# A change to a kernel

A Trainium2 kernel in Tile for eight cores. Each change is traced through the code before it is run; then its result is given, and at the end why.

## The inputs

From the reference program:

~~~python
D_MODEL = 1024
BATCH = 1
SEQ = 256
DEPTH = 1
GRID_W = 64
CTX_LEN = 256
DA_HEADS = 4
DA_QK_DIM = 64
DA_V_DIM = 2 * DA_QK_DIM
DA_WIDTH = DA_HEADS * DA_V_DIM
Q_BLOCK = 128
ROPE_THETA = 10000.0
ROPE_FREQS = DA_QK_DIM // 4
HY_WIDTH = D_MODEL // 2
HY_EMB_DIM = 33
HY_BANDS = (HY_EMB_DIM - 1) // 2
HY_FILTER_WIDTH = 64
HY_DECAY_TARGET = 1e-2
HY_FAST_DECAY = 0.3
HY_SLOW_DECAY = 1.5
N_EXPERTS = 32
TOP_K = 4
D_FF_EXPERT = D_MODEL
SWIGLU_LIMIT = 7.0
SWIGLU_ALPHA = 1.702
EXPERT_BLOCK = 256
EPS = 1e-6
Q_COLS = DA_HEADS * 2 * DA_QK_DIM
K_COLS = DA_HEADS * 2 * DA_QK_DIM
V_COLS = DA_WIDTH
HY_COLS = 3 * HY_WIDTH
GATE_COLS = 2 * D_MODEL
IN_COLS = Q_COLS + K_COLS + V_COLS + HY_COLS + GATE_COLS
IN_SPLITS = (Q_COLS, Q_COLS + K_COLS, Q_COLS + K_COLS + V_COLS, Q_COLS + K_COLS + V_COLS + HY_COLS)
kernel_name = "hybrid_diffattn_hyena_moe_dit_block"
~~~

The reference program's inputs, by name, type and shape, before any split over the cores:

~~~text
x: bfloat16 [1, 256, 1024]
c: bfloat16 [1, 1024]
ctx: bfloat16 [1, 256, 1024]
c_ctx: bfloat16 [1024]
ada_w: bfloat16 [1, 1024, 6144]
ada_b: bfloat16 [1, 6144]
norm1_g: bfloat16 [1, 1024]
norm2_g: bfloat16 [1, 1024]
w_in: bfloat16 [1, 1024, 5120]
b_in: bfloat16 [1, 5120]
q_norm_g: bfloat16 [1, 64]
k_norm_g: bfloat16 [1, 64]
lambda_q1: bfloat16 [1, 64]
lambda_k1: bfloat16 [1, 64]
lambda_q2: bfloat16 [1, 64]
lambda_k2: bfloat16 [1, 64]
subln_g: bfloat16 [1, 128]
conv_w: bfloat16 [1, 3, 1536]
conv_b: bfloat16 [1, 1536]
filt_w1: bfloat16 [1, 33, 64]
filt_b1: bfloat16 [1, 64]
filt_w2: bfloat16 [1, 64, 64]
filt_b2: bfloat16 [1, 64]
filt_w3: bfloat16 [1, 64, 64]
filt_b3: bfloat16 [1, 64]
filt_w4: bfloat16 [1, 64, 1024]
filt_freq: bfloat16 [1, 64]
hyena_bias: bfloat16 [1, 512]
w_up_a: bfloat16 [1, 512, 1024]
w_up_b: bfloat16 [1, 512, 1024]
w_out: bfloat16 [1, 1024, 1024]
router_w: bfloat16 [1, 1024, 32]
router_b: bfloat16 [1, 32]
exp_w1: bfloat16 [1, 32, 1024, 2048]
exp_b1: bfloat16 [1, 32, 2048]
exp_w2: bfloat16 [1, 32, 1024, 1024]
exp_b2: bfloat16 [1, 32, 1024]
~~~

## The kernel

This version passes the check below. Parts that the changes do not touch are left out, as marked.

~~~python
import math
from contextlib import ExitStack
import numpy as np
import concourse.bass as bass
import concourse.tile as tile
from concourse import mybir
F32 = mybir.dt.float32
BF = mybir.dt.bfloat16
ACT = mybir.ActivationFunctionType
OP = mybir.AluOpType
AX = mybir.AxisListType
RG = [list(range(8))]
C8 = ("core_a", "core_b", "hbm")
EPS = 1e-6
CAP = 64
DEPTH = 4
CHUNKS = [(0, 512), (512, 512)]
WBUFS = 5
WBUFS2 = 3
def input_shard_spec():
    return {
        "c": (None, C8),
        "c_ctx": (C8,),
        "ada_w": (None, C8, None),
        "w_up_a": (None, None, C8),
        "w_up_b": (None, None, C8),
        "w_out": (None, C8, None),
        "exp_w1": (None, C8, None, None),
        "exp_b1": (None, C8, None),
        "exp_w2": (None, C8, None, None),
        "exp_b2": (None, C8, None),
    }
def _bf(a):
    import ml_dtypes
    return np.ascontiguousarray(a, dtype=np.float32).astype(ml_dtypes.bfloat16)
def _const_rope():
    p = np.arange(128)
    freqs = 10000.0 ** (-np.arange(16) / 16.0)
    t = np.arange(256)
    pos = np.where(((p % 64) // 32 == 0)[:, None], (t // 64)[None, :], (t % 64)[None, :])
    ang = pos * freqs[p % 16][:, None]
    return np.concatenate([np.cos(ang), np.sin(ang)], 1).astype(np.float32)
def _const_bf():
    p = np.arange(128)
    upper = (p[:, None] < p[None, :]).astype(float)
    iota = np.tile(np.arange(CAP)[None, :], (128, 1))
    sel16 = (p[:, None] % 16 == np.arange(16)[None, :]).astype(float)
    s = np.arange(256)
    w = 2 * math.pi * (s[None, :] + 0.5) / 512.0
    ang = s[:, None] * w
    tabs = []
    for m in (np.cos(ang), np.sin(ang), np.cos(ang).T, np.sin(ang).T):
        tabs.append(m.reshape(2, 128, 256).transpose(1, 0, 2).reshape(128, 512))
    sel4 = np.zeros((128, 256))
    for e in range(4):
        sel4[e, e * 64 : (e + 1) * 64] = 1.0
    blk = (p[:, None] // 64 == p[None, :] // 64).astype(float)
    perm = np.zeros((128, 128))
    for m in range(128):
        if (m % 32) < 16:
            perm[m + 16, m] = -1.0
        else:
            perm[m - 16, m] = 1.0
    return _bf(np.concatenate([upper, iota, sel16, sel4, blk, perm] + tabs, 1))
def _const_filter():
    L = 256
    t = np.linspace(0.0, 1.0, L)[:, None]
    w = 2.0 * math.pi * np.arange(L)[:, None] / L
    f = np.linspace(1e-4, 15, 16)
    z = np.concatenate([t, np.cos(f * w), -np.sin(f * w)], axis=-1)
    zt = np.ascontiguousarray(z.T).astype(np.float32)
    deltas = np.abs(np.linspace(math.log(1e-2) / 1.5, math.log(1e-2) / 0.3, 512))
    decay = np.exp(-t * deltas).astype(np.float32)
    return zt, decay
def kernel(tc, ins, outs):
    nc = tc.nc
    V, S, G, T = nc.vector, nc.scalar, nc.gpsimd, nc.tensor
    out = outs[0]
    zt_np, decay_np = _const_filter()
    ident_d = nc.inline_tensor(_bf(np.eye(128)), name="constident")
    zt_d = nc.inline_tensor(zt_np, name="constzt")
    cf_d = nc.inline_tensor(_const_rope(), name="constrope")
    cb_d = nc.inline_tensor(_const_bf(), name="constb")
    decay_d = nc.inline_tensor(decay_np, name="constdecay")
    pid_v = nc.vector.partition_id()
    pid_g = nc.gpsimd.partition_id()
    pid_t = nc.tensor.partition_id()
    stack = ExitStack()
    persist = stack.enter_context(tc.sbuf_pool(name="persist", bufs=1))
    wp = stack.enter_context(tc.sbuf_pool(name="wp", bufs=WBUFS))
    psp = stack.enter_context(tc.psum_pool(name="ps", bufs=8))
    def ps(shape, dt=F32):
        return psp.tile(shape, dt, tag="ps", name="ps")
    def order(later, *earlier, cls=mybir.DependencyClass.NoSync):
        for e in earlier:
            tc.add_manual_dep(
                later.ins,
                e.ins.name,
                mybir.DependencyInfo(cls, mybir.DependencyReason.DATA),
                reason="engine order",
            )
        return later
    bulk = []
    def bulk_piece(o, i):
        d = nc.sync.dma_start(out=o, in_=i)
        if len(bulk) >= DEPTH:
            tc.add_manual_dep(
                d.ins,
                bulk[-DEPTH].ins.name,
                mybir.DependencyInfo(mybir.DependencyClass.Sync, mybir.DependencyReason.DATA),
                reason="bulk loads leave room for exchanges",
            )
        bulk.append(d)
    slots = [wp] * WBUFS
    w1t = {}
    w2t = {}
    def load_w1(e, hf):
        t = slots.pop(0).tile([128, 8, 1024], BF, tag="w", name=f"w1_{e}_{hf}")
        for k in range(8):
            bulk_piece(t[:, k, :], ins["exp_w1"][0, e, k * 128 : (k + 1) * 128, hf * 1024 : (hf + 1) * 1024])
        w1t[e, hf] = t
    def load_w2_pair():
        ts = [slots.pop(0).tile([128, 8, 1024], BF, tag="w", name=f"w2_{e}") for e in (2, 3)]
        for lo, w in CHUNKS:
            kk_ = 1024 // w
            for k in range(0, 8, kk_):
                for j in range(2):
                    src = ins["exp_w2"][0, 2 + j, k * 128 : (k + kk_) * 128, lo : lo + w]
                    bulk_piece(ts[j][:, k : k + kk_, lo : lo + w], src.rearrange("(k p) n -> p k n", p=128))
        w2t[2], w2t[3] = ts
    def load_w2(e):
        t = slots.pop(0).tile([128, 8, 1024], BF, tag="w", name=f"w2_{e}")
        for k in range(8):
            bulk_piece(t[:, k, :], ins["exp_w2"][0, e, k * 128 : (k + 1) * 128, :])
        w2t[e] = t
    loads = [lambda e=e, h=h: load_w1(e, h) for e in (0, 1) for h in (0, 1)]
    loads += [lambda: load_w2(0), lambda: load_w2(1)]
    loads += [lambda e=e, h=h: load_w1(e, h) for e in (2, 3) for h in (0, 1)]
    loads += [load_w2_pair]
    next_load = [0]
    def load_more():
        if next_load[0] < len(loads):
            loads[next_load[0]]()
            next_load[0] += 1
    identb = persist.tile([128, 128], BF, name="identb")[:]
    cb = persist.tile([128, 720], BF, name="cb")
    upper = cb[:, 0:128]
    iota = cb[:, 128:192]
    sel16 = cb[:, 192:208]
    sel4 = cb[:, 208:464]
    onesb = persist.tile([128, 128], BF, name="onesb")[:]
    onesf = persist.tile([128, 128], F32, name="onesf")
    identf = persist.tile([128, 128], F32, name="identf")
    epsc = persist.tile([128, 1], F32, name="epsc")
    negh = persist.tile([128, 1], F32, name="negh")
    A2 = persist.tile([128, 8], F32, name="A2")
    sh2 = persist.tile([128, 8], F32, name="sh2")
    g1h = persist.tile([128, 8], F32, name="g1h")
    g2h = persist.tile([128, 8], F32, name="g2h")
    wrA = persist.tile([128, 8, 32], F32, name="wrA")
    lb = persist.tile([32, 32], F32, name="lb")
    xw = persist.tile([128, 8, 32], F32, name="xw")
    xwb = persist.tile([128, 8, 2, 2, 16], BF, name="xwb")
    uTb = persist.tile([128, 8, 32], BF, name="uTb")
    sq2 = persist.tile([128, 8, 32], F32, name="sq2")
    hs = persist.tile([32, 1024], BF, name="hs")
    H = persist.tile([128, 2, 1024], BF, tag="H", name="H")
    Wg = persist.tile([128, 2, 4], F32, name="Wg")
    early_cm = tc.sbuf_pool(name="early", bufs=1)
    E = early_cm.__enter__()
    def tiny(o, i):
        nc.sync.dma_start(out=o, in_=i)
    vec = E.tile([128, 2, 128], BF, name="vec")
    V.memset(vec[:], 0.0)
    ccol = E.tile([128, 2], BF, name="ccol")
    adaw0 = E.tile([128, 2048], BF, tag="a0", name="adaw0")
    zt = E.tile([33, 256], F32, tag="u", name="zt")
    nc.scalar.dma_start(out=ccol[:, 0:1], in_=ins["c"].rearrange("o p -> p o"))
    nc.scalar.dma_start(out=ccol[:, 1:2], in_=ins["c_ctx"].rearrange("(p o) -> p o", o=1))
    for i in range(2):
        bulk_piece(adaw0[:, i * 1024 : (i + 1) * 1024], ins["ada_w"][0, :, i * 1024 : (i + 1) * 1024])
    nc.scalar.dma_start(out=identb, in_=ident_d[:, :])
    q = nc.gpsimd
    q.dma_start(out=vec[88:89, 0, 0:64], in_=ins["filt_b1"][:, :])
    q.dma_start(out=vec[89:90, 0, 0:64], in_=ins["filt_b2"][:, :])
    q.dma_start(out=vec[90:91, 0, 0:64], in_=ins["filt_b3"][:, :])
    q.dma_start(out=vec[91:92, 0, 0:64], in_=ins["filt_freq"][:, :])
    q.dma_start(out=vec[0:48, 0, :], in_=ins["ada_b"].rearrange("o (m p) -> (o m) p", p=128))
    q.dma_start(out=vec[48:56, 0, :], in_=ins["norm1_g"].rearrange("o (m p) -> (o m) p", p=128))
    X4 = E.tile([128, 4, 1024], BF, tag="X", name="X4")
    fw1b = E.tile([33, 64], BF, name="fw1b")
    fwb = E.tile([64, 2, 64], BF, name="fwb")
    for i in range(4):
        bulk_piece(X4[:, i, :], (ins["x"], ins["ctx"])[i // 2][0, (i % 2) * 128 : (i % 2 + 1) * 128, :])
        if i == 0:
            tiny(fw1b[:], ins["filt_w1"][0])
            tiny(zt[:], zt_d[:, :])
    pid_s = nc.sync.partition_id()
    WI = ins["w_in"]
    BI = ins["b_in"]
    hd_s = (pid_s // 2) * 128
    wqkv = E.tile([128, 3, 8, 128], BF, tag="wqkv", name="wqkv")
    fw4b = E.tile([64, 2, 64], BF, name="fw4b")
    cf = E.tile([128, 512], F32, name="cf")
    adaw1 = E.tile([128, 4096], BF, name="adaw1")
    decay = E.tile([128, 2, 64], F32, name="decay")
    why = E.tile([128, 3, 8, 64], BF, tag="why", name="why")
    cdft = E.tile([128, 4, 2, 256], BF, tag="cdft", name="cdft")
    tinies = [(fwb[:, 0, :], ins["filt_w2"][0]), (fwb[:, 1, :], ins["filt_w3"][0])]
    tinies.append((vec[62:65, 1, :], BI.rearrange("o (m p) -> (o m) p", p=512)[0:3, bass.ds(hd_s, 128)]))
    tinies.append((vec[61:62, 1, 0:64], ins["hyena_bias"][:, bass.ds(pid_s * 64, 64)]))
    tinies.append((vec[73:76, 1, 0:64], BI.rearrange("o (m p) -> (o m) p", p=512)[3:6, bass.ds(pid_s * 64, 64)]))
    tinies.append((vec[76:85, 1, 0:64], ins["conv_w"].rearrange("o t (s c) -> (o t s) c", c=512)[:, bass.ds(pid_s * 64, 64)]))
    tinies.append((vec[85:88, 1, 0:64], ins["conv_b"].rearrange("o (s c) -> (o s) c", c=512)[:, bass.ds(pid_s * 64, 64)]))
    tinies.append((vec[56:58, 1, :], BI.rearrange("o (m p) -> (o m) p", p=1024)[3:5, bass.ds(pid_s * 128, 128)]))
    tinies.append((fw4b[:], ins["filt_w4"][0].rearrange("k (s c) -> k s c", s=2)[:, :, bass.ds(pid_s * 64, 64)]))
    tinies.append((decay[:], decay_d[:, bass.ds(pid_s * 64, 64)].rearrange("(a p) c -> p a c", p=128)))
    def big(o, i):
        bulk_piece(o, i)
        if tinies:
            tiny(*tinies.pop(0))
    def ld_qkv(i):
        for h in range(2):
            big(
                wqkv[:, i, 4 * h : 4 * h + 4, :],
                WI[0, 512 * h : 512 * h + 512, bass.ds(hd_s + 512 * i, 128)].rearrange("(k p) n -> p k n", p=128),
            )
# ... lines 228 to 240 left out
    ET = mybir.EngineType
# ... lines 242 to 248 left out
    selv = E.tile([128, 128], BF, name="selv")
    V.memset(selv[:], 0.0)
    V.memset(selv[64:65, :], 1.0)
    rbz = E.tile([128, 32], BF, name="rbz")
    V.memset(rbz[:], 0.0)
    hzz = E.tile([64, 2, 3, 258], F32, name="hzz")
# ... lines 255 to 258 left out
    cfl = E.tile([128, 2], F32, name="cfl")
    cth = E.tile([128, 2], F32, name="cth")
    chl = E.tile([128, 2, 2], BF, name="chl")
# ... lines 262 to 269 left out
    adar = [
        E.tile([128, 8, 32], F32, name="adar0"),
        E.tile([128, 8, 64], F32, name="adar1"),
    ]
    adas = [E.tile([128, n, 2], F32, name=f"adas{n}") for n in adan]
    def ada_part(i):
        n = adan[i]
        adp = ps([128, n, 4])
        for m in range(n):
            T.matmul(adp[:, m, :], lhsT=adaw[i][:, m * 128 : (m + 1) * 128], rhs=chl[:].rearrange("p a b -> p (a b)"), start=True, stop=True)
        adah = E.tile([128, n, 2], F32, name=f"adah{n}")
        V.tensor_copy(adah[:], adp[:, :, 0:2])
        V.tensor_tensor(adas[i][:], adah[:], adp[:, :, 2:4], op=OP.add)
    def ada_exchange(i):
        with tc.collective(replica_groups=RG, shared_outs=[adar[i][:]], sems=1) as cc:
            (r0,) = cc.sems
            inc = cc.remote_dma_broadcast_einops(adar[i][:], adas[i][:].rearrange("p a b -> p (a b)"), remote_sem=r0, repeat="R p f -> S p R f")
            cc.wait_inc(r0, inc, acquire=[adar[i][:]])
# ... lines 288 to 296 left out
    fw1 = E.tile([33, 64], F32, name="fw1")
    fwf = E.tile([64, 2, 64], F32, name="fwf")
    fw4 = E.tile([64, 128], F32, name="fw4")
    frt = E.tile([64, 1], F32, name="frt")
    bfr = E.tile([64, 3], F32, name="bfr")
    hid = E.tile([64, 256], F32, tag="sqc", name="hid")
    arg = E.tile([64, 256], F32, tag="tmpx", name="arg")
    rnd = E.tile([64, 256], F32, tag="rawc", name="rnd")
    MAGIC = 12582912.0
    fps = [None] * 3
    def f_mm(l):
        fps[l] = ps([64, 256])
        if l == 0:
            T.matmul(fps[l][:], lhsT=fw1[:], rhs=zt[:], start=True, stop=True)
        else:
            T.matmul(fps[l][:], lhsT=fwf[:, l - 1, :], rhs=hid[:], start=True, stop=True)
    def f_id(l):
        S.activation(arg[:], fps[l][:], ACT.Identity, scale=frt[:], bias=bfr[:, l : l + 1])
    def f_red(l):
        V.tensor_scalar(rnd[:], arg[:], MAGIC, MAGIC, op0=OP.add, op1=OP.subtract)
        V.tensor_tensor(arg[:], arg[:], rnd[:], op=OP.subtract)
    def f_sin(l):
        S.activation(hid[:], arg[:], ACT.Sin, scale=6.28318)
    ss = E.tile([128, 4], F32, name="ss")
    rs = E.tile([128, 4], F32, name="rs")
    rB = E.tile([128, 512], F32, name="rB")
    junk = E.tile([128, 2, 1024], BF, tag="tw", bufs=3, name="junk")
    sqa = lambda i: S.activation(junk[:, 0], X4[:, i, :], ACT.Square, accum_out=ss[:, i : i + 1])
    xTb = E.tile([128, 8, 512], BF, name="xTb")
    tps = []
    def x_t(k):
        tp = ps([128, 512], BF)
        for i in range(4):
            T.transpose(tp[:, i * 128 : (i + 1) * 128], X4[:, i, k * 128 : (k + 1) * 128], identb)
        tps.append(tp)
    ev = lambda k, c: c(xTb[:, k, :], tps[k][:])
    vtA = E.tile([128, 128], F32, name="vtA")
    vps = ps([128, 128], BF)
    ad0 = E.tile([128, 16, 2], F32, name="ad0")
    A1 = E.tile([128, 8, 2], F32, name="A1")
    shl = E.tile([128, 8, 4], BF, name="shl")
    wq2 = E.tile([128, 2, 8, 128], BF, tag="a0", name="wq2")
    def product(i, g, eng):
        tw = E.tile([128, 8, 128], F32, tag="tw", bufs=3, name="tw")
        eng.tensor_tensor(tw[:], wqkv[:, i], A1[:, :, g : g + 1].broadcast_to([128, 8, 128]), op=OP.mult)
        return tw
# ... lines 343 to 373 left out
    wk2 = E.tile([128, 2, 2, 8, 128], BF, tag="X", name="wk2")
# ... lines 375 to 381 left out
    dr = E.tile([128, 4, 128], F32, tag="kn", name="dr")
# ... lines 383 to 400 left out
    def proj8(o, w, rhs_of, hl):
        for k in range(8):
            T.matmul(o, lhsT=w[:, k, :], rhs=rhs_of(k), start=(hl == 0 and k == 0), stop=(hl == 1 and k == 7))
# ... lines 404 to 416 left out
    vtB = E.tile([128, 128], F32, name="vtB")
# ... lines 418 to 424 left out
    wg = E.tile([128, 2, 8, 128], BF, name="wg")
# ... lines 426 to 431 left out
    wub = E.tile([64, 8, 128], BF, name="wub")
    bulk_piece(wub[:], ins["w_up_b"][0].rearrange("(r c) d -> c r d", c=64))
    wua = E.tile([128, 4, 128], BF, name="wua")
    bulk_piece(wua[:], ins["w_up_a"][0].rearrange("(h e) d -> e h d", e=128))
    wout = E.tile([128, 1024], BF, name="wout")
    bulk_piece(wout[:], ins["w_out"][0])
    wr = E.tile([128, 8, 32], BF, name="wr")
# ... lines 439 to 442 left out
    xm = [E.tile([128, 256], BF, name=f"xm{k}") for k in range(8)]
    def modulated(k):
        xn = E.tile([128, 256], F32, tag="xn", bufs=3, name="xn")
        G.tensor_tensor(xn[:], xTb[:, k, 0:256], rB[:, 0:256], op=OP.mult)
        S.activation(xm[k][:], xn[:], ACT.Identity, scale=A1[:, k, 0:1], bias=ad0[:, k, 0:1])
    for k in range(3):
        modulated(k)
    blkf = E.tile([128, 128], F32, name="blkf")
    V.tensor_copy(blkf[:], cb[:, 464:592])
    permf = E.tile([128, 128], F32, name="permf")
    V.tensor_copy(permf[:], cb[:, 592:720])
    shh = E.tile([128, 2, 2], F32, name="shh")
    shb = E.tile([128, 2, 2], F32, name="shb")
# ... lines 456 to 459 left out
    kn = E.tile([128, 512], F32, tag="kn", name="kn")
    qf = E.tile([128, 128], F32, name="qf")
# ... lines 462 to 465 left out
    class Norm:
        def __init__(self, src, rbs, n, bias, gcol, nm, dst, rope):
            self.src, self.rbs, self.n, self.bias, self.gcol, self.dst, self.rope = src, rbs, n, bias, gcol, dst, rope
            self.tmp = E.tile([128, n], F32, tag="tmp" + nm, name="tmp" + nm)
            self.raw = E.tile([128, n], F32, tag="raw" + nm, name="raw" + nm)
            self.sq = E.tile([128, n], F32, tag="sq" + nm, name="sq" + nm)
        def a(self):
            V.tensor_tensor(self.tmp[:], self.src[:], self.rbs, op=OP.mult)
            S.activation(self.sq[:], self.tmp[:], ACT.Square, bias=self.bias)
            V.tensor_scalar(self.raw[:], self.tmp[:], self.bias, vt[:, self.gcol : self.gcol + 1], op0=OP.add, op1=OP.mult)
        def b(self):
            self.sp = ps([128, self.n])
            T.matmul(self.sp[:], lhsT=blkf[:], rhs=self.sq[:], start=True, stop=True)
            if self.rope is not None:
                self.rp = ps([128, self.n])
                T.matmul(self.rp[:], lhsT=permf[:], rhs=self.raw[:], start=True, stop=True)
                G.tensor_tensor(self.tmp[:], self.raw[:], self.rope[0], op=OP.mult)
        def c(self):
            S.activation(self.sq[:], self.sp[:], ACT.Ln, bias=epsc[:], scale=1.0 / 64)
            S.activation(self.sq[:], self.sq[:], ACT.Exp, scale=-0.5)
        def d(self):
            if self.rope is not None:
                V.tensor_tensor(self.raw[:], self.rp[:], self.rope[1], op=OP.mult)
                V.tensor_tensor(self.raw[:], self.raw[:], self.tmp[:], op=OP.add)
            V.tensor_tensor(self.dst, self.raw[:], self.sq[:], op=OP.mult)
# ... lines 491 to 512 left out
    wv2 = E.tile([128, 8, 128], BF, name="wv2")
# ... lines 514 to 517 left out
    def h_mm(s_):
        hps[s_] = ps([64, 256])
        for k in range(8):
            T.matmul(hps[s_][:], lhsT=why[:, s_, k, :], rhs=xm[k][:], start=(k == 0), stop=(k == 7))
    def h_bias(s_):
        S.activation(hz[:, s_, 1:257], hps[s_][:], ACT.Identity, bias=vt[0:64, 73 + s_ : 74 + s_])
    cw = lambda s_, tap: vt[0:64, 76 + 3 * tap + s_ : 77 + 3 * tap + s_]
    cbias = lambda s_: vt[0:64, 85 + s_ : 86 + s_]
    def h_conv(s_):
        V.tensor_scalar(z[:, s_], hz[:, s_, 1:257], cw(s_, 1), cbias(s_), op0=OP.mult, op1=OP.add)
        V.scalar_tensor_tensor(z[:, s_], hz[:, s_, 0:256], cw(s_, 0), z[:, s_], op0=OP.mult, op1=OP.add)
        V.scalar_tensor_tensor(z[:, s_], hz[:, s_, 2:258], cw(s_, 2), z[:, s_], op0=OP.mult, op1=OP.add)
    def h_conv_pool(s_):
        zt_ = E.tile([64, 256], F32, tag="xn", bufs=3, name="zt_")
        G.tensor_scalar(z[:, s_], hz[:, s_, 1:257], cw(s_, 1), cbias(s_), op0=OP.mult, op1=OP.add)
        for tap in (0, 2):
            G.tensor_scalar(zt_[:], hz[:, s_, tap : tap + 256], cw(s_, tap), None, op0=OP.mult)
            G.tensor_tensor(z[:, s_], z[:, s_], zt_[:], op=OP.add)
# ... lines 536 to 539 left out
    pm = E.tile([128, 2, 512], F32, tag="tw", bufs=3, name="pm")
    sums = E.tile([128, 2], F32, name="sums")
    nmx = E.tile([128, 2], F32, name="nmx")
    sps = [None, None]
    def s_mm(m):
        sps[m] = ps([128, 512])
        T.matmul(sps[m][:], lhsT=qf[m * 64 : (m + 1) * 64, :], rhs=kn[m * 64 : (m + 1) * 64, :], start=True, stop=True)
    def s_max(m):
        V.reduce_max(nmx[:, m : m + 1], sps[m][:], axis=AX.X)
        V.tensor_scalar(nmx[:, m : m + 1], nmx[:, m : m + 1], -0.125, None, op0=OP.mult)
        S.activation(pm[:, m, :], sps[m][:], ACT.Exp, bias=nmx[:, m : m + 1], scale=0.125, accum_out=sums[:, m : m + 1])
    lt = E.tile([64, 2], F32, name="lt")
# ... lines 552 to 566 left out
    vsb = E.tile([128, 4, 128], BF, name="vsb")
    vcs = E.tile([128, 128], F32, name="vcs")
# ... lines 569 to 583 left out
    le = E.tile([128, 2], F32, name="le")
    S.activation(le[:], lps[:], ACT.Exp)
    lam = E.tile([128, 1], F32, name="lam")
    u = E.tile([64, 256], F32, tag="u", name="u")
    ub = E.tile([64, 256], BF, name="ub")
# ... lines 589 to 595 left out
    pc = E.tile([128, 512], BF, tag="tmpx", name="pc")
# ... lines 597 to 600 left out
    ksd = E.tile([128, 2, 2, 64], BF, name="ksd")
    kk = E.tile([128, 2, 2, 64], F32, tag="tmpc", name="kk")
# ... lines 603 to 610 left out
    uT = E.tile([128, 2, 64], BF, name="uT")
# ... lines 612 to 615 left out
    pT = E.tile([128, 4, 128], BF, tag="rawx", name="pT")
# ... lines 617 to 627 left out
    kf = E.tile([128, 2, 2, 64], F32, tag="sqx", name="kf")
    S.mul(kf[:], kfp[:], 1.0 / 256)
    T12 = E.tile([128, 2, 2, 2, 64], F32, tag="tw", bufs=3, name="T12")
    V.tensor_tensor(T12[:, 0], up[:], kf[:, :, 0, :].unsqueeze(2).broadcast_to([128, 2, 2, 64]), op=OP.mult)
    V.tensor_tensor(T12[:, 1], up[:], kf[:, :, 1, :].unsqueeze(2).broadcast_to([128, 2, 2, 64]), op=OP.mult)
    Y = E.tile([128, 2, 2, 64], BF, name="Y")
# ... lines 634 to 638 left out
    so = E.tile([128, 1], F32, name="so")
    jo = E.tile([128, 128], F32, tag="sqq", name="jo")
    S.activation(jo[:], op_[:], ACT.Square, accum_out=so[:])
    ro = E.tile([128, 1], F32, name="ro")
# ... lines 643 to 651 left out
    on = E.tile([128, 128], BF, name="on")
# ... lines 653 to 655 left out
    oaT = E.tile([128, 128], BF, name="oaT")
    V.tensor_scalar(oaT[:], otp[:], vt[:, 58:59], 0.8, op0=OP.mult, op1=OP.mult)
    V.scalar_tensor_tensor(u[:], u[:], vt[0:64, 61:62], yp[:], op0=OP.mult, op1=OP.add)
    obT = E.tile([64, 256], BF, name="obT")
    V.tensor_tensor(obT[:], u[:], z[:, 0], op=OP.mult)
    oag = E.tile([128, 8, 128], BF, tag="kn", name="oag")
    obg = E.tile([64, 8, 256], BF, tag="wqkv", name="obg")
# ... lines 663 to 668 left out
    hb = E.tile([128, 2], F32, name="hb")
    V.tensor_scalar(hb[:], vt[:, 56:58], 0.5, None, op0=OP.mult)
    th = E.tile([128, 2, 256], F32, tag="tw", bufs=3, name="th")
# ... lines 672 to 677 left out
    ad1 = E.tile([128, 32], F32, name="ad1")
# ... lines 679 to 685 left out
    wrf = E.tile([128, 8, 32], F32, tag="rawc", name="wrf")
    V.tensor_copy(wrf[:], wr[:])
    sh2b = E.tile([128, 8, 32], F32, tag="sqc", name="sh2b")
    V.tensor_copy(sh2b[:], sh2[:].unsqueeze(2).broadcast_to([128, 8, 32]))
    xown = E.tile([128, 8, 32], BF, name="xown")
# ... lines 691 to 697 left out
    mab = E.tile([128, 2, 256], F32, tag="T12", name="mab")
    V.scalar_tensor_tensor(mab[:, 0], th[:, 0, :], 1.0, uap[:], op0=OP.add, op1=OP.mult)
    V.scalar_tensor_tensor(mab[:, 1], th[:, 1, :], 1.0, ubp[:], op0=OP.add, op1=OP.mult)
    mg = E.tile([128, 256], BF, name="mg")
    V.tensor_tensor(mg[:], mab[:, 0], mab[:, 1], op=OP.add)
    pt_s = [E.tile([128, 4, 256], BF, name="pt_s0", tag="why"), E.tile([128, 4, 256], BF, name="pt_s1", tag="cdft")]
    pr_all = E.tile([128, 2, 8, 4, 32], BF, tag="X", name="pr")
# ... lines 705 to 732 left out
    L = late
# ... lines 734 to 737 left out
    b1 = L.tile([128, 4, 128], BF, name="b1")
    b2 = L.tile([128, 4, 128], BF, name="b2")
# ... lines 740 to 744 left out
    sqs = persist.tile([128, 32], F32, name="sqs")
# ... lines 746 to 754 left out
    r2 = persist.tile([32, 1], F32, name="r2")
# ... lines 756 to 759 left out
    lg = persist.tile([32, 32], F32, name="lg")
    V.scalar_tensor_tensor(lg[:], lgp[:], r2[:], lb[:], op0=OP.mult, op1=OP.add)
    m8 = persist.tile([32, 8], F32, name="m8")
    V.max(m8[:], lg[:])
    nm = persist.tile([32, 1], F32, name="nm")
    V.tensor_scalar(nm[:], m8[:, 0:1], -1.0, None, op0=OP.mult)
    ex = persist.tile([32, 32], F32, name="ex")
    S.activation(ex[:], lg[:], ACT.Exp, bias=nm[:])
    S.preload_act_table_set("exp_and_others")
    sw = persist.tile([32, 1], F32, name="sw")
    wts = persist.tile([32, 32], F32, name="wts")
# ... lines 771 to 783 left out
    xrow = L.tile([128, 2, 1024], BF, name="xrow")
# ... lines 785 to 793 left out
    b1c = L.tile([128, 4, 16], F32, name="b1c")
# ... lines 795 to 798 left out
    pof = L.tile([128, 2, 1024], BF, name="pof")
    mkb = L.tile([128, 2, 4], BF, name="mkb")
    rk = L.tile([128, 2, 4], F32, name="rk")
    oh = L.tile([128, 2, 4, CAP], BF, name="oh")
    ohw = L.tile([128, 2, 4, CAP], BF, name="ohw")
    xg = L.tile([128, 8, 256], BF, tag="xg", name="xg")
# ... lines 805 to 818 left out
                k = 2 * kh + j
                for a in range(2):
                    T.matmul(gp[:, j, :], lhsT=H[:, a, k * 128 : (k + 1) * 128], rhs=oh[:, a, es].rearrange("p e s -> p (e s)"), start=(a == 0), stop=(a == 1))
            V.tensor_tensor(
                xg[:, 2 * kh : 2 * kh + 2, p_ * 128 : (p_ + 1) * 128],
                gp[:],
                sh2[:, 2 * kh : 2 * kh + 2].unsqueeze(2).broadcast_to([128, 2, 128]),
                op=OP.add,
            )
    gather(0)
    G.memset(pof[:], 0.0)
    while next_load[0] < len(loads):
        load_more()
    acts = []
    def dense(w, rhs, bias, t0, nt, ks, o=None, c0=None):
        c0 = t0 * 128 if c0 is None else c0
        if o is None:
            o = ps([128, nt, CAP])
            T.matmul(o[:], lhsT=bias, rhs=identb[:, t0 : t0 + nt].unsqueeze(2).broadcast_to([128, nt, CAP]), start=True, stop=False)
        for k in ks:
            for t in range(nt):
                T.matmul(o[:, t, :], lhsT=w[:, k, c0 + t * 128 : c0 + (t + 1) * 128], rhs=rhs(k), start=False, stop=(k == 7 and t == nt - 1))
        return o
    def up_proj(e, between=None):
        halves = []
        gt = L.tile([128, 512], F32, tag="gt", name="gt")
        ut = L.tile([128, 512], F32, tag="ut", name="ut")
        sg = L.tile([128, 512], F32, tag="sg", name="sg")
        at = L.tile([128, 8, CAP], BF, tag="at", bufs=4, name="at")
        for hf, o in enumerate((gt, ut)):
            gps = ps([128, 8, CAP])
            for f in range(8):
                for k in range(8):
                    T.matmul(gps[:, f, :], lhsT=w1t[e, hf][:, k, f * 128 : (f + 1) * 128], rhs=xg[:, k, e * CAP : (e + 1) * CAP], start=(k == 0), stop=(k == 7))
            bc = b1c[:, e, hf * 8 : hf * 8 + 8].unsqueeze(2).broadcast_to([128, 8, CAP])
            V.tensor_tensor(o[:].rearrange("p (f s) -> p f s", f=8), gps[:], bc, op=OP.add)
            if hf == 0:
                V.tensor_scalar(gt[:], gt[:], 7.0, None, op0=OP.min)
                S.activation(sg[:], gt[:], ACT.Tanh, scale=0.5 * 1.702)
                if between is not None:
                    between()
                V.scalar_tensor_tensor(sg[:], sg[:], 1.0, gt[:], op0=OP.add, op1=OP.mult)
        V.tensor_scalar(ut[:], ut[:], 7.0, -7.0, op0=OP.min, op1=OP.max)
        V.scalar_tensor_tensor(at[:].rearrange("p f s -> p (f s)"), ut[:], 1.0, sg[:], op0=OP.add, op1=OP.mult)
        acts.append(at)
    def scaled(o, yT, j, t0, nt):
        V.tensor_tensor(yT[:, t0 : t0 + nt, j, :], o[:], g2h[:, t0 : t0 + nt].unsqueeze(2).broadcast_to([128, nt, CAP]), op=OP.mult)
    def rows(yT, y, t0, nt):
        for h, cp in enumerate((S.copy, V.tensor_copy)):
            n2 = nt // 2
            tp = ps([128, n2 * 128], BF)
            for t in range(n2):
                T.transpose(tp[:, t * 128 : (t + 1) * 128], yT[:, t0 + h * n2 + t].rearrange("p j s -> p (j s)"), identb)
            cp(y[:, (t0 + h * n2) * 128 : (t0 + (h + 1) * n2) * 128], tp[:])
    yT = [L.tile([128, 8, 2, CAP], BF, name=f"yT{i}") for i in range(2)]
    ysb = [L.tile([128, 1024], BF, name=f"y{i}") for i in range(2)]
    st = L.tile([128, 2, 256], BF, name="st")
    up_proj(0)
    front_cm.__exit__(None, None, None)
    gather(1)
    V.tensor_tensor(b2[:], b2[:], b2[:], op=OP.add)
    for a in range(2):
        V.tensor_tensor(ohw[:, a], oh[:, a], Wg[:, a, :].unsqueeze(2).broadcast_to([128, 4, CAP]), op=OP.mult)
    cps = ps([1, 4])
    for a in range(2):
        T.matmul(cps[:], lhsT=onesb[:, 0:1], rhs=mkb[:, a, :], start=(a == 0), stop=(a == 1))
    cmx = L.tile([1, 1], F32, name="cmx")
    cmi = L.tile([1, 1], mybir.dt.int32, name="cmi")
    V.reduce_max(cmx[:], cps[:], axis=AX.X)
    V.tensor_copy(cmi[:], cmx[:])
    up_proj(1)
    for j in range(2):
        scaled(dense(w2t[j], lambda k: acts[j][:, k, :], b2[:, j, :], 0, 8, range(8)), yT[0], j, 0, 8)
    REST = 256 - CAP
    parts = [(0, 128), (128, REST - 128)]
    most = nc.values_load(cmi[0:1, 0:1], min_val=0, max_val=256)
    with tc.If(most > CAP):
        ohf = L.tile([128, 2, REST], BF, name="ohf")
        owf = L.tile([128, 2, REST], BF, name="owf")
        rkb = L.tile([128, 2], F32, name="rkb")
        stf = L.tile([128, 2, 256], BF, name="stf")
        xgf = L.tile([128, 8, REST], BF, name="xgf")
        atf = L.tile([128, 8, REST], BF, name="atf")
        yf = L.tile([128, 2, 1024], BF, name="yf")
        def dense_rest(wt, bias, col, rhs):
            o = ps([128, REST])
            T.matmul(o[:], lhsT=bias, rhs=col.broadcast_to([128, REST]), start=True, stop=False)
            for k in range(8):
                T.matmul(o[:], lhsT=wt[:, k, :], rhs=rhs[:, k, :], start=False, stop=(k == 7))
            return o
        with tc.For_i(0, 4) as e:
            ee = bass.ds(e, 1)
            for b in range(REST // CAP):
                V.tensor_scalar(rkb[:], rk[:, :, ee].rearrange("p a e -> p (a e)"), -float(CAP * (b + 1)), None, op0=OP.add)
                V.tensor_tensor(
                    ohf[:, :, b * CAP : (b + 1) * CAP],
                    iota.unsqueeze(1).broadcast_to([128, 2, CAP]),
                    rkb[:].unsqueeze(2).broadcast_to([128, 2, CAP]),
                    op=OP.is_equal,
                )
            V.tensor_tensor(owf[:], ohf[:], Wg[:, :, ee].broadcast_to([128, 2, REST]), op=OP.mult)
            for c, (c0, cw_) in enumerate(parts):
                tp = ps([128, 256], BF)
                for a in range(2):
                    T.transpose(tp[0:cw_, a * 128 : (a + 1) * 128], owf[:, a, c0 : c0 + cw_], identb)
                V.tensor_copy(stf[0:cw_, c, :], tp[0:cw_, :])
            with tc.For_i(0, 8) as k:
                gp = ps([128, REST])
                for a in range(2):
                    T.matmul(gp[:], lhsT=H[:, a, bass.ds(k * 128, 128)], rhs=ohf[:, a, :], start=(a == 0), stop=(a == 1))
                V.tensor_scalar(xgf[:, bass.ds(k, 1), :].rearrange("p a s -> p (a s)"), gp[:], sh2[:, bass.ds(k, 1)], None, op0=OP.add)
            with tc.For_i(0, 8) as f:
                wt2 = [L.tile([128, 8, 128], BF, name=f"wt{i}") for i in range(2)]
                for i in range(2):
                    src = ins["exp_w1"][0, ee, :, bass.ds(f * 128 + i * 1024, 128)]
                    nc.gpsimd.dma_start(out=wt2[i][:], in_=src.rearrange("e (k p) n -> p (e k) n", p=128))
                bias = b1[:, ee, :].rearrange("p e n -> p (e n)")
                og = dense_rest(wt2[0], bias, identb[:, bass.ds(f, 1)], xgf)
                ou = dense_rest(wt2[1], bias, identb[:, bass.ds(f + 8, 1)], xgf)
                gt = L.tile([128, 512], F32, tag="gt", name="gt")[:, 0:REST]
                ut = L.tile([128, 512], F32, tag="ut", name="ut")[:, 0:REST]
                sg = L.tile([128, 512], F32, tag="sg", name="sg")[:, 0:REST]
                V.tensor_scalar(gt, og[:], 7.0, None, op0=OP.min)
                S.activation(sg, gt, ACT.Tanh, scale=0.5 * 1.702)
                V.scalar_tensor_tensor(sg, sg, 1.0, gt, op0=OP.add, op1=OP.mult)
                V.tensor_scalar(ut, ou[:], 7.0, -7.0, op0=OP.min, op1=OP.max)
                V.scalar_tensor_tensor(atf[:, bass.ds(f, 1), :].rearrange("p a s -> p (a s)"), ut, 1.0, sg, op0=OP.add, op1=OP.mult)
            with tc.For_i(0, 8) as t:
                wt = L.tile([128, 8, 128], BF, name="wt0")
                src = ins["exp_w2"][0, ee, :, bass.ds(t * 128, 128)]
                nc.gpsimd.dma_start(out=wt[:], in_=src.rearrange("e (k p) n -> p (e k) n", p=128))
                o = dense_rest(wt, b2[:, ee, :].rearrange("p e n -> p (e n)"), identb[:, bass.ds(t, 1)], atf)
                yTf = L.tile([128, REST], BF, name="yTf")
                V.tensor_scalar(yTf[:], o[:], g2h[:, bass.ds(t, 1)], None, op0=OP.mult)
                for c, (c0, cw_) in enumerate(parts):
                    tp = ps([128, 128], BF)
                    T.transpose(tp[0:cw_, :], yTf[:, c0 : c0 + cw_], identb)
                    V.tensor_copy(yf[0:cw_, c, bass.ds(t * 128, 128)], tp[0:cw_, :])
            for a in range(2):
                for n in range(2):
                    o = ps([128, 512])
                    for c, (c0, cw_) in enumerate(parts):
                        T.matmul(o[:], lhsT=stf[0:cw_, c, a * 128 : (a + 1) * 128], rhs=yf[0:cw_, c, n * 512 : (n + 1) * 512], start=(c == 0), stop=(c == 1))
                    V.tensor_tensor(pof[:, a, n * 512 : (n + 1) * 512], pof[:, a, n * 512 : (n + 1) * 512], o[:], op=OP.add)
    tail_cm = tc.manual_schedule(engines={ET.PE, ET.DVE, ET.Activation, ET.Pool})
    tail_cm.__enter__()
    def pair0():
        rows(yT[0], ysb[0], 0, 8)
        stp = ps([128, 2, 256], BF)
        for pr_ in range(2):
            for a in range(2):
                T.transpose(stp[:, pr_, a * 128 : (a + 1) * 128], ohw[:, a, 2 * pr_ : 2 * pr_ + 2, :].rearrange("p e s -> p (e s)"), identb)
        V.tensor_copy(st[:], stp[:])
    up_proj(2, pair0)
    up_proj(3)
    ov = out[0].rearrange("(r a j) d -> a r j d", r=8, a=2)
    state = [{} for _ in CHUNKS]
    def pieces(c):
        lo, w = CHUNKS[c]
        kb = 1024 // w
        os_ = state[c]["os"] = [None, None]
        for k in range(0, 8, kb):
            for j in range(2):
                os_[j] = dense(w2t[2 + j], lambda k: acts[2 + j][:, k, :], b2[:, 2 + j, :], lo // 128, w // 128, range(k, k + kb), o=os_[j])
            yield
    def base(c):
        lo, w = CHUNKS[c]
        cs = slice(lo, lo + w)
        ops = state[c]["ops"] = []
        for a in range(2):
            op2 = ps([128, w])
            T.matmul(op2[:], lhsT=st[:, 0, a * 128 : (a + 1) * 128], rhs=ysb[0][:, cs], start=True, stop=False)
            T.matmul(op2[:], lhsT=identb, rhs=pof[:, a, cs], start=False, stop=False)
            ops.append(op2)
    def base2(c):
        lo, w = CHUNKS[c]
        state[c]["fp"] = [ps([16, w]) for _ in range(2)]
        for a in range(2):
            T.matmul(state[c]["fp"][a][:], lhsT=sel16, rhs=xrow[:, a, lo : lo + w], start=True, stop=False)
    def scale(c):
        lo, w = CHUNKS[c]
        for j in range(2):
            scaled(state[c]["os"][j], yT[1], j, lo // 128, w // 128)
    def combine(c):
        lo, w = CHUNKS[c]
        cs = slice(lo, lo + w)
        po = L.tile([128, 2, w], BF, tag="po", bufs=2, name="po")
        for a in range(2):
            op2 = state[c]["ops"][a]
            T.matmul(op2[:], lhsT=st[:, 1, a * 128 : (a + 1) * 128], rhs=ysb[1][:, cs], start=False, stop=True)
            (S.copy if a == 0 else V.tensor_copy)(po[:, a, :], op2[:])
        fr = state[c]["fr"] = L.tile([128, 2, w], BF, tag=("gt", "sg", "fr2")[c], name="fr")
        with tc.collective(replica_groups=RG, shared_outs=[fr[:]], sems=1) as cc:
            (r0,) = cc.sems
            inc = cc.remote_dma_broadcast_einops(fr[:], po[:], remote_sem=r0, rearrange="R (S j) a d -> S (R j) a d")
            cc.wait_inc(r0, inc, acquire=[fr[:]])
    def final(c):
        lo, w = CHUNKS[c]
        cs = slice(lo, lo + w)
        fr = state[c]["fr"]
        fo = L.tile([16, 2, w], BF, tag="fo", bufs=2, name="fo")
        for a in range(2):
            fp = state[c]["fp"][a]
            T.matmul(fp[:], lhsT=sel16, rhs=fr[:, a, :], start=False, stop=True)
            (S.copy if a == 0 else V.tensor_copy)(fo[:, a, :], fp[:])
        fc = L.tile([128, 2, w], BF, tag=("ut", "xg", "fc2")[c], name="fc")
        with tc.collective(replica_groups=RG, shared_outs=[fc[:]], sems=1) as cc:
            (r0,) = cc.sems
            inc = cc.remote_dma_broadcast_einops(fc[:], fo[:], remote_sem=r0, repeat="R j a d -> S (R j) a d")
            cc.wait_inc(r0, inc, acquire=[fc[:]])
        nc.sync.dma_start(out=ov[0][:, :, cs], in_=fc[:, 0, :])
        (nc.scalar if c == n_ch - 1 else nc.sync).dma_start(out=ov[1][:, :, cs], in_=fc[:, 1, :])
    n_ch = len(CHUNKS)
    base(0)
    for _ in pieces(0):
        pass
    scale(0)
    for c in range(n_ch):
        lo, w = CHUNKS[c]
        todo = pieces(c + 1) if c + 1 < n_ch else iter(())
        next(todo, None)
        base2(c)
        rows(yT[1], ysb[1], lo // 128, w // 128)
        if c + 1 < n_ch:
            base(c + 1)
        next(todo, None)
        combine(c)
        for _ in todo:
            pass
        if c + 1 < n_ch:
            scale(c + 1)
        if c > 0:
            final(c - 1)
    final(n_ch - 1)
    tail_cm.__exit__(None, None, None)
    stack.close()
~~~

## The check

Each version is built for the chip and then run in the instruction-level simulator with its race detector on. The run must end, and the outputs must be finite and agree with the reference within bounds. A version can fail by a data race, a semaphore race, a deadlock, NaN or inf, wrong values, a read of memory that it has not written, or a refusal by the build. The simulator fills memory that was never written with NaN and refuses most reads of bytes that still belong to an earlier tile. Tile gives a tile its slot at its first write; tiles of one tag take their slots in the order in which the code first writes them, while other ready work may be reordered; a deadlock over slots is found when the kernel is built.

## Change 1, to the kernel above

~~~diff
--- before.py
+++ after.py
@@ -14,7 +14,7 @@
 EPS = 1e-6
 CAP = 64
 DEPTH = 4
-CHUNKS = [(0, 512), (512, 512)]
+CHUNKS = [(0, 512), (512, 256), (768, 256)]
 WBUFS = 5
 WBUFS2 = 3
 def input_shard_spec():
~~~

### Trace

1. The diff has one hunk: `CHUNKS` goes from two pairs of width 512 to (0,512), (512,256), (768,256). It touches the pieces of `load_w2_pair`, the tail tiles `os`, `ops`, `fp`, `tp` (all tag "ps", eight buffers), `po`, `fr`, `fo`, `fc`, the number of collectives, and `n_ch`, now 3.

2. Loads. `kk_ = 1024 // w` is 2, 4, 4. For w=512, k runs 0,2,4,6; for w=256, k runs 0,4. The destination `ts[j][:, k : k + kk_, lo : lo + w]` is [128,4,256], and the source is 512 rows by 256 columns viewed as p k n, the same shape. Columns 0..1023 are covered once. `bulk_piece` still chains at DEPTH 4. Nothing is left unwritten in `w2t[2]` and `w2t[3]`.

3. Shapes. `dense` gets t0 = 0, 4, 6 and nt = 4, 2, 2; c0 = 512 and 768 for the later chunks, so the weight columns match. `stop=(k == 7 and t == nt - 1)` falls on k=7, t=1, in the second piece, which starts at k=4. `rows` with nt=2 has n2=1: two tiles of [128,128], writing columns 512..639 and 640..767, then 768..895 and 896..1023. The output slices `cs` match. Operands stay in their legal memories.

4. SBUF tags. `("gt", "sg", "fr2")[c]` and `("ut", "xg", "fc2")[c]` have an entry for c=2. [128,2,256] BF is 1024 bytes per partition, so the new "fr2" and "fc2" add 2 KiB per buffer; the total cannot be formed from the printed lines. `po` and `fo` have two buffers: the third `po` takes the slot of chunk 0, whose broadcast precedes it. No fault appears here.

5. PSUM slots. Does every trip fit eight? `ps` always uses tag "ps" in `psp` with `bufs=8`, and a PSUM tile is padded to a bank, so narrower tiles save no slot. Before the loop: `base(0)` holds ops0 (2), `pieces(0)` adds os0 (4), and `scale(0)` reads os0 for the last time (2).

6. Trip c=0. `next(todo, None)` opens os1: 4. `base2(0)` opens fp0: 6. `rows` opens two `tp`: 8, freed by their copies: 6. `base(1)` opens ops1: 8. The second `next` finishes os1 at k=4..7 with no new tile. `combine(0)` ends ops0: 6. `scale(1)` ends os1: 4. Still held are fp0, because `if c > 0: final(c - 1)` skips this trip, and ops1.

7. Trip c=1, formerly the last. The old code had `todo` empty here: fp0 2, ops1 2, fp1 2, plus two `tp` makes 8, an exact fit. Now c+1 < 3, so `pieces(2)` opens os2: fp0, ops1, os2 are 6. `base2(1)` opens fp1: 8. Then `rows(yT[1], ysb[1], 4, 2)` wants a slot for `tp`, and none is free.

8. Who could free one? os2 ends in `scale(2)`, after its second piece, which is written on PE after these transposes. ops1 ends in `combine(1)`, whose matmul reads `ysb[1][:, cs]`, which `rows` itself must write. fp1 ends in `final(1)`, on the next trip. fp0 ends in `final(0)`, whose `T.matmul(fp[:], lhsT=sel16, rhs=fr[:, a, :]...)` and copies come at the end of this trip.

9. Could `final(0)` run ahead? Its data, fr0, comes from `combine(0)` and does not depend on this `rows`, and it opens no PSUM tile. However, the tail lies inside `tc.manual_schedule(engines={ET.PE, ET.DVE, ET.Activation, ET.Pool})`, which names PE, DVE and ACT. Taken as keeping the written order on these engines, PE stands at the first transpose of `rows` and never reaches the matmul of `final(0)`. The transpose waits on a slot that only later PE work frees: a cycle.

10. The last trip, c=2, would hold fp1 and ops2, add fp2 and two `tp`: 8, which fits. `base(2)` in trip 1 would also have asked for two more. Only trip 1 overruns.

11. Weighing: shapes, indices and load coverage hold up. The slot count in trip 1 reaches 8 before `rows` asks for more, and every release stands later in the manually ordered PE stream. This depends on no timing, so the forecast is a deadlock over PSUM slots, found at build. The remaining doubt is whether the manual schedule lets `final(0)` move ahead.

Verdict before the run: it deadlocks (chance of passing: 8 in 100).

### Result

The version deadlocked.

~~~text
concourse.bass_interp.DeadlockException: Deadlock detected!
Tile ps_2249 (needed by I-2250, InstMatmult from kernel.py::871) is waiting for a slot of tag 'ps' (without tag= or offset=, a tile's tag is its name) of pool 'ps' (bufs=8); all of that tag's slots are held by ps_2179, ps_2180, ps_2191, ps_2194, ps_2225, ps_2235, ps_2245, ps_2246.
If the tiles on a line above must be live at the same time, raise bufs= for their tag or give some of them another tag.
Core 0, ins I-2251, InstTensorCopy from kernel.py::872 deadlocked waiting for instruction I-2250, InstMatmult from kernel.py::871 to complete in instruction I-2251
Core 0, ins I-2253, InstMatmult from kernel.py::871 deadlocked waiting for instruction I-2250, InstMatmult from kernel.py::871 to start in instruction I-2253
Core 0, ins I-2254, InstTensorCopy from kernel.py::872 deadlocked waiting for instruction I-2253, InstMatmult from kernel.py::871 to complete in instruction I-2254
Core 0, ins I-2256, InstMatmult from kernel.py::990 deadlocked waiting for instruction I-2253, InstMatmult from kernel.py::871 to start in instruction I-2256
Core 0, ins I-2257, InstMatmult from kernel.py::991 deadlocked waiting for instruction I-2256, InstMatmult from kernel.py::990 to start in instruction I-2257
Core 0, ins I-2257, InstMatmult from kernel.py::991 deadlocked waiting for instruction I-2253, InstMatmult from kernel.py::871 to start in instruction I-2257
Core 0, ins I-2259, InstMatmult from kernel.py::990 deadlocked waiting for instruction I-2257, InstMatmult from kernel.py::991 to start in instruction I-2259
Core 0, ins I-2259, InstMatmult from kernel.py::990 deadlocked waiting for instruction I-2256, InstMatmult from kernel.py::990 to start in instruction I-2259
Core 0, ins I-2260, InstMatmult from kernel.py::991 deadlocked waiting for instruction I-2256, InstMatmult from /
~~~

## Trying a fix

Steps 7 to 9 hold. `ps_2249` is the first `tp` of `rows` in trip 1; the holders are fp0 (`ps_2179`, `ps_2180`), ops1 (2191, 2194), os2 (2225, 2235) and fp1 (2245, 2246). Only fp1 can be opened later: its sole reader is `final(1)`. The message is cut.

~~~diff
--- before.py
+++ after.py
@@ -1038,5 +1038,4 @@
         todo = pieces(c + 1) if c + 1 < n_ch else iter(())
         next(todo, None)
-        base2(c)
         rows(yT[1], ysb[1], lo // 128, w // 128)
         if c + 1 < n_ch:
@@ -1048,4 +1047,5 @@
         if c + 1 < n_ch:
             scale(c + 1)
+        base2(c)
         if c > 0:
             final(c - 1)
~~~

Trip 1 now holds fp0, ops1 and os2 (6) when `rows` adds two `tp`: 8. Their copies free both, `base(2)` reaches 8 again, `combine(1)` and `scale(2)` leave 4, and fp1 makes 6. Trips 0 and 2 peak at 6. Every `base2(c)` still precedes `final(c)`. What remains is the SBUF total with `fr2` and `fc2`, which the printed lines do not give, and the extra collectives. Chance of passing: 85 in 100.

The patched version passed the check.

The run confirms the build and the outputs under the check, the SBUF total and the extra collectives included; the patched version was not run on a chip. It cures the cycle and keeps the three chunks. "Only fp1 can be opened later" is false: `base(1)` could also open ops1 just before `combine(1)`. The move gives up the `xrow` matmuls ahead of `rows` in all trips, though only trip 1 overran, which still peaks at 8.

## Why change 1 failed

The deciding rule is eight slots of tag "ps" handed out in written order, with PE held to that order inside `tc.manual_schedule`; it comes from `bufs=8` in the code and from the waits in the message. Before the change, the last trip held fp0, ops1 and fp1 plus two transposes, exactly 8, because `todo` was empty there.

On a chip. The build stops while the instructions are being ordered, so no program exists and nothing reaches a chip.

The trace in hindsight. Steps 5 to 8 decided it, with step 7 naming the ninth tile. Their counts hold when recounted, and so does the peak of 8 in trip 2 of step 10.

Step 9 rested on a reading of `tc.manual_schedule` that no printed line defines. The result settles it: I-2259 waits for I-2257 to start, so the PE order is kept. Step 4 left the space total open, but the patched version has the same chunks and built.

To carry over. When a software-pipelined loop in a manually ordered section gains a trip, recount the live tiles of each tag in the new middle trip, where the next chunk's tiles overlap ones held for a delayed stage; a last-trip count that exactly fits says nothing about it.
